# A change to a kernel

A Trainium2 kernel in Tile. Each change is traced through the code before it is run; then its result is given, and at the end why.

## The inputs

From the reference program:

~~~python
D_MODEL = 1024
BATCH = 1
SEQ = 256
DEPTH = 2
GRID_W = 64
CTX_LEN = 256
EPS = 1e-6
ROPE_BASE = 10000.0
ATTN_BLOCK = 128
A_HEADS = 4
A_DK = 128
A_DV = 128
A_WIDTH = A_HEADS * A_DK
HGRN_CHUNK = 16
B_HEADS = 4
B_HALF = 64
B_DV = 2 * B_HALF
B_WIDTH = B_HEADS * B_DV
EVEN_IN = 5 * A_WIDTH + 3 * B_WIDTH
C_HEADS = 16
C_KV_HEADS = 4
C_HEAD_DIM = 64
C_WINDOW = 128
ODD_IN = (C_HEADS + 2 * C_KV_HEADS) * C_HEAD_DIM
N_EXPERTS = 16
N_GROUPS = 4
EXPERTS_PER_GROUP = N_EXPERTS // N_GROUPS
TOP_K = 2
D_EXPERT = 1024
MOE_BLOCK = 128
N_EVEN = (DEPTH + 1) // 2
N_ODD = DEPTH // 2
F32 = jnp.float32
DEPTH_2 = 1
F_GROUP_W = 128
F_WIDTH = D_MODEL // 2
F_GROUPS = F_WIDTH // F_GROUP_W
D_INNER = (3 * D_MODEL) // 2
SSD_HEAD_DIM = 64
SSD_HEADS = D_INNER // SSD_HEAD_DIM
SSD_GROUPS = 4
D_STATE = 128
CONV_W = 3
CHUNK = 128
CONV_CH = D_INNER + 2 * SSD_GROUPS * D_STATE
N_BRANCH = 2
P_IN = F_WIDTH + D_INNER + CONV_CH + 2 * SSD_HEADS + N_BRANCH * D_MODEL
EC_FACTOR = 2
def setup_inputs(seed=0):
    out = dict(first_inputs(seed))
    for name, value in second_inputs(seed + 1).items():
        if name != "x":
            out[name + "_2"] = value
    return out
def setup_inputs(seed=0):
    import zlib
    import numpy as np
    out = dict(_drawn_inputs(seed))
    spreads = {}
    factors = {'hgrn_lb_logits': 3.872,
     'hgrn_onorm_g': 3.215,
     'swa_sink': 8.0,
     'norm_ffn_post_2': 4.029,
     'd_skip_2': 2.953}
    for name, (base, spread) in spreads.items():
        noise = np.random.default_rng([zlib.crc32(name.encode()), seed]).standard_normal(out[name].shape)
        drawn = base * np.exp(spread * noise) if base else spread * noise
        out[name] = __import__('jax').numpy.asarray(drawn.astype(out[name].dtype))
    for name, factor in factors.items():
        out[name] = (out[name] * factor).astype(out[name].dtype)
    return out
~~~

## The kernel

This version passes the check below. Parts that the changes do not touch are left out, as marked.

~~~python
import math
from contextlib import ExitStack
import concourse.bass as bass
import concourse.tile as tile
from concourse import mybir
F = mybir.dt.float32
FR = mybir.dt.float32r
BF = mybir.dt.bfloat16
I32 = mybir.dt.int32
U8 = mybir.dt.uint8
AF = mybir.ActivationFunctionType
OP = mybir.AluOpType
AX = mybir.AxisListType
D = 1024
KT = 8
# ... lines 16 to 18 left out
        self.off, self.n, self.parts = {}, 0, []
    def add(self, name, a):
        a = a.reshape(128, -1)
        self.off[name] = (self.n, a.shape[1])
        self.n += a.shape[1]
        self.parts.append(a)
    def array(self):
        import numpy as np
        return np.ascontiguousarray(np.concatenate(self.parts, axis=1).astype(np.float32, copy=False))
def pack_params(inp):
# ... lines 29 to 32 left out
    def rep(v):
        v = np.asarray(v).reshape(1, -1)
        return np.broadcast_to(v, (128, v.shape[1]))
# ... lines 36 to 65 left out
def pack_consts():
    import numpy as np
    f = np.float32
    i = np.arange(128)
    p = Pack()
    p.add("id", np.eye(128))
# ... lines 72 to 79 left out
    t = np.arange(256)
    inv = (f(1.0) / (f(10000.0) ** (np.arange(0, 32, 2, dtype=f) / f(32)))).astype(f)
# ... lines 82 to 91 left out
    q = np.arange(256)
# ... lines 93 to 104 left out
    p.add("sln", (-np.sin(th) * s).reshape(2, 128, 256).transpose(1, 0, 2))
    p.add("e24", (i[:, None] % 32 == np.arange(24)[None, :]) & (i[:, None] < 96))
    p.add("stk", ((i[:, None] % 32) == np.arange(16)[None, :]))
    p.add("grp", i[:, None] == 32 * np.arange(4)[None, :])
    p.add("e16", np.broadcast_to(np.arange(16), (128, 16)))
    p.add("d4", np.broadcast_to(4 - np.arange(4), (128, 4)))
    lane = i[:, None] + 128 * np.arange(4)[None, :]
# ... lines 112 to 118 stand in the diff
    out = {}
    for part, names in CONST_PARTS.items():
        q = Pack()
        for n in names:
            o, w = p.off[n]
            i = list(p.off).index(n)
            q.add(n, p.parts[i])
        out[part] = q
    return out
CONST_PARTS = {
    "con": ["id", "e24", "trif", "trib", "stk", "grp", "e16", "d4", "lane", "slot32"],
    "tmp": ["mnegf", "mnegb", "band", "tris"],
    "iota": ["iota"],
# ... lines 132 to 138 stand in the diff
    i = np.arange(128)
    m = np.zeros((128, 7, 128), np.float32)
    for l in range(7):
        h = 1 << l
        m[:, l] = (i[:, None] // (2 * h) == i[None, :] // (2 * h)) & (i[:, None] // h != i[None, :] // h)
    return m.reshape(128, 896)
# ... lines 145 to 150 left out
class Weights:
    def __init__(self, tiles, per):
        self.tiles, self.per = tiles, per
    def __call__(self, k, i, j):
        return self.tiles[k // self.per][:, k % self.per, i:j]
class Ahead:
    def __init__(self, k, W, seq):
        self.k, self.W, self.seq, self.w, self.next = k, W, list(seq), {}, None
    def prepare(self):
        self.next = None
        if self.seq and self.seq[0]:
# ... lines 162 to 164 left out
            self.next = self.k.parts(self.w[c0], m)
    def take(self, h, n):
        while self.seq[0] is None:
            self.seq.pop(0)
        if self.next is None:
# ... lines 170 to 174 left out
class K:
    def __init__(self, tc, A, poff, coff, probe, stop):
        self.tc, self.nc, self.A = tc, tc.nc, A
# ... lines 178 to 184 left out
    def C(self, name):
        if name == "ones":
            return self.ones
        for part, off in self.coff.items():
            if name in off:
                o, n = off[name]
                return self.cons[part][:, o:o + n]
    def load_const(self, part, tile, eng=None):
        n = sum(w for _, w in self.coff[part].values())
        (eng or self.nc.scalar).dma_start(tile[:, :n], self.A[part])
        self.cons[part] = tile
    def ps(self, n=512, name="ps"):
        t = self.psum.tile([128, 512], F, name="ps")
        return t[:, :n] if n != 512 else t
    def phase(self, n4, n3, n2, nw=0, keep=False):
        self.end_phase(keep)
        self.nphase += 1
        pool = lambda on, w, n, side: on.enter_context(
            self.tc.tile_pool(name=f"work{w}_{self.nphase}", bufs=n, side=side))
# ... lines 204 to 231 left out
    def u4(self, name="u4"):
        return self.big[1024].tile([128, 1024], F, tag="u4", name=name)
    def u3(self, name="u3"):
        return self.big[768].tile([128, 768], F, tag="u3", name=name)
    def u2(self, name="u2"):
        return self.big[512].tile([128, 512], F, tag="u2", name=name)
    def x4(self, name="x"):
        return self.xp.tile([128, 1024], F, tag="x", name=name)
    def sm(self, n, dt=F, name="sm"):
        w = 32 if n <= 32 else 64 if n <= 64 else 128
        return self.smalls[w].tile([128, n], dt, tag=f"s{w}", name=name)
    def keep(self, n, name, dt=F):
        return self.const.tile([128, n], dt, name=name)
    def mm(self, out, lhsT, rhs, start, stop):
        self.nc.tensor.matmul(out, lhsT, rhs, start=start, stop=stop)
    def tr(self, out, in_):
        self.nc.tensor.transpose(out, in_, self.C("id"))
    def copy(self, out, in_, eng=None):
        if eng is None:
            self.flip ^= 1
            eng = "v" if self.flip else "s"
        if eng == "v":
            self.nc.vector.tensor_copy(out, in_)
        else:
            self.nc.scalar.activation(out, in_, AF.Copy)
    def ts(self, out, a, s1, s2=None, op0=OP.mult, op1=None):
        if s2 is None:
            self.nc.vector.tensor_scalar(out, a, s1, None, op0=op0)
        else:
            self.nc.vector.tensor_scalar(out, a, s1, s2, op0=op0, op1=op1 or OP.add)
    def tt(self, out, a, b, op):
        self.nc.vector.tensor_tensor(out, a, b, op=op)
    def mul(self, out, a, b):
        self.tt(out, a, b, OP.mult)
    def add(self, out, a, b):
        self.tt(out, a, b, OP.add)
    def stt(self, out, a, s, b, op0, op1):
        self.nc.vector.scalar_tensor_tensor(out, a, s, b, op0=op0, op1=op1)
    def act(self, out, in_, f, **kw):
        self.nc.scalar.activation(out, in_, f, **kw)
# ... lines 272 to 276 left out
        tiles = []
# ... lines 278 to 284 left out
        tiles = []
# ... lines 286 to 323 left out
    def square(self, acc, views, j, nt, scale=None, eng=None):
# ... lines 325 to 335 left out
        for b in range(n // 128):
            self.nc.tensor.matmul(acc[32 * b:32 * b + 32, 0:128], self.C("ones")[:, 0:32],
                                  s[:, b * 128:(b + 1) * 128], start=(j == 0), stop=(j == nt - 1),
                                  tile_position=(0, 32 * b))
# ... lines 340 to 347 left out
    def rms_steps(self, cols, width, acc=None):
        n = sum(t.shape[-1] for t in cols[0])
        if acc is None:
            acc = self.ps(128)
# ... lines 352 to 366 left out
        self.act(t, c, AF.Exp, scale=-1.0)
        self.ts(t, t, 1.0, op0=OP.add)
# ... lines 369 to 372 left out
        for _ in self.gemv_steps(*a):
            pass
    def gemv_steps(self, src, cs, bias, modT, chunks):
        for n in chunks:
            w = self.wcols(src, n * 512)
            pg = self.ps(128)
            for kt in range(KT):
                for g in range(4):
                    self.nc.tensor.matmul(pg[32 * g:32 * g + 32, :], cs[:, kt, :],
                                          w(kt, g * 128, (g + 1) * 128),
                                          start=(kt == 0), stop=(kt == KT - 1),
                                          tile_position=(0, 32 * g))
# ... lines 385 to 404 left out
        for kt in range(KT):
# ... lines 406 to 415 left out
    def stat_add(self, st, h, b, v):
# ... lines 417 to 422 left out
        if i == 1:
            for j in range(2):
                x = self.u2("xT").rearrange("p (k n) -> p k n", k=2)
                self.copy(x, st["tp"][j])
                for k in range(2):
                    m = 4 * h + 2 * j + k
                    g = 32 * (m % 4)
                    self.nc.tensor.matmul(st["raw"][g:g + 32, 256 * q:256 * q + 256], st["ra"][:, q, m, :], x[:, k],
                                          start=(m < 4 and q == 0), stop=(m >= 4), tile_position=(0, g),
                                          skip_group_check=True)
    def logits(self, st):
        nb = 2 * st["n"]
        r = self.token_rms(st["s"])
        kr = self.keep(nb, "rtok")
# ... lines 437 to 449 left out
    def token_squares(self, v, scale=1.0):
# ... lines 451 to 469 left out
    def normed(self, X, diag, a, c, out):
        for m in range(KT):
# ... lines 472 to 474 left out
            hi, lo, v = out(m)
# ... lines 476 to 481 left out
    def pieces(self, t, n):
        return [t[:, 1024 // n * j:1024 // n * (j + 1)] for j in range(n)]
# ... lines 484 to 489 left out
    def shift_rows(self, S, i, t=None):
# ... lines 491 to 494 left out
    def normmod(self, parts, A, S, rp=None):
# ... lines 496 to 498 left out
        per = 1024 // n
# ... lines 500 to 509 left out
    def first_norm(self, parts, cs, mod):
        acc = self.ps(128)
# ... lines 512 to 521 left out
        A = self.keep(16, "a0").rearrange("p (k i) -> p k i", i=2)
        h = [[], []]
        for half in range(2):
# ... lines 525 to 530 left out
            for j in (4 * half, 4 * half + 2):
# ... lines 532 to 539 left out
                hi, lo = (self.u4(n).rearrange("p (k n) -> p k n", k=2) for n in ("hh", "hl"))
# ... lines 541 to 566 left out
        live = [s if isinstance(s, tuple) else (s, 1) for s in streams]
# ... lines 568 to 581 left out
    def even(self, hT, fill):
# ... lines 583 to 587 left out
        first = {"fwd": 512, "bwd": 1024, "q": 0, "v": 1536, "aq": 2560, "ak": 3072, "av": 3584, "g": 2048}
# ... lines 589 to 679 left out
        on = self.keep(1, "on_half")
# ... lines 681 to 809 left out
        acc = self.ps(128)
# ... lines 811 to 841 left out
        mx, sm = self.sm(2), self.sm(2)
# ... lines 843 to 864 left out
        at = self.u2("at")
# ... lines 866 to 933 left out
    def route_steps(self, p, nb, l, after_counts=None):
# ... lines 935 to 938 left out
        self.act(aff, p, AF.Exp, scale=-1.0)
        self.ts(aff, aff, 1.0, op0=OP.add)
# ... lines 941 to 973 left out
        self.oh = (oh1, oh2)
        out = self.keep(6 * nb, f"rt{l}").rearrange("p (j b) -> p j b", j=6)
        e16 = self.C("e16").unsqueeze(1).to_broadcast([128, nb, 16])
        for k, oh in enumerate((oh1, oh2)):
            self.total(oh, pre, nb, out[:, 2 + k])
        def rest():
# ... lines 980 to 982 left out
            ws = self.sm(nb)
# ... lines 984 to 987 left out
    def moe0(self, X, htok, srow, kr, lg, modT):
        nc, A = self.nc, self.A
        self.load_const("iota", self.u2("ciota"))
        h2d = self.dram.tile([640, 1024], F, name="h2d")
# ... lines 992 to 1012 left out
        e, r, wt = rt[:, 0:2], rt[:, 2:4], rt[:, 4:6]
# ... lines 1014 to 1034 left out
        self.ts(ov, r, 127.5, op0=OP.is_gt)
        Wg, Wu, Wd = A["moe_w_gate"][0], A["moe_w_up"][0], A["moe_w_down"][0]
        w = self.wrows(Wg[0])
        ready = [self.wparts(w, kt) for kt in range(READY)]
        def add(b, f, t):
            if b % 2 == 0:
                self.shift_rows(modT[:, 40:48, :], b // 2, t)
            self.mul(f, f, t)
            self.add(X[b], X[b], f)
        self.overflow(0, 512, 128, rt, cnt, ov, lambda: h2d, add)
        last = 15 * 128
        pos = self.keep(8, "pos0").rearrange("p (k b) -> p k b", k=2)
# ... lines 1047 to 1049 left out
        self.ts(posi, pos, float(last), op0=OP.min)
# ... lines 1051 to 1055 left out
        xT = self.t8(xg[0])
# ... lines 1057 to 1072 left out
        ys, held = {}, []
# ... lines 1074 to 1080 left out
        def weights():
            self.ring2_end()
            held.extend(self.wtile(2, 1024) for _ in range(3))
            p = self.ps()
            for b in range(4):
                o, u = self.sm(128), self.sm(128)
                self.ts(o, iota, pos[:, 0, b:b + 1], wt[:, 0, b:b + 1], OP.is_equal, OP.mult)
                self.ts(u, iota, pos[:, 1, b:b + 1], wt[:, 1, b:b + 1], OP.is_equal, OP.mult)
                self.add(o, o, u)
                self.tr(p[:, b * 128:(b + 1) * 128], o)
            self.copy(held[2][:, 1, 0:512], p, "s")
        py, nxt = None, {}
        for x in range(16):
# ... lines 1094 to 1105 left out
            if x < 15:
                xT = nxt["x"]
# ... lines 1108 to 1139 left out
    def overflow(self, l, T, C, rt, cnt, ov, store_h, add):
        nc, tc, A = self.nc, self.tc, self.A
# ... lines 1142 to 1148 left out
        with tc.If(most > C):
            h2d = store_h()
# ... lines 1151 to 1157 left out
            ow = self.dram.tile([ns + 1024, 1], F, name=f"ow{l}")
# ... lines 1159 to 1166 left out
            tgt, tr = v(self.sm(2 * nb)), v(self.sm(2 * nb))
# ... lines 1168 to 1177 left out
            for k in range(2):
                for b in range(nb):
                    at = bass.IndirectOffsetOnAxis(ap=ti[:, k, b:b + 1], axis=0)
                    nc.gpsimd.indirect_dma_start(out=otok, out_offset=at, in_=tki[:, b:b + 1], in_offset=None)
                    at = bass.IndirectOffsetOnAxis(ap=ti[:, k, b:b + 1], axis=0)
                    nc.gpsimd.indirect_dma_start(out=ow, out_offset=at, in_=rt[:, 4 + k, b:b + 1], in_offset=None)
            Wg, Wu, Wd = A["moe_w_gate"][l], A["moe_w_up"][l], A["moe_w_down"][l]
            ix, wx = self.keep(1, f"ix{l}", I32), self.keep(1, f"wx{l}")
            xg, hT = self.u4("xgo"), self.u4("hTo").rearrange("p (k n) -> p k n", k=8)
            xT = self.u4("xTo").rearrange("p (k n) -> p k n", k=8)
            wb = [self.u4("wo") for _ in range(2)]
            pb = [self.ps() for _ in range(4)]
            with tc.For_i(0, 16) as e:
                ne = nc.values_load(ci[0:1, bass.ds(e, 1)], min_val=0, max_val=T)
                for r in range(NB):
                    with tc.If(ne > C + 128 * r):
                        s0 = e * (NB * 128) + r * 128
# ... lines 1195 to 1225 left out
    def split(self, w, hi, lo):
        self.act(hi.bitcast(FR), w, AF.Copy)
        self.tt(lo.bitcast(FR), w, hi, OP.subtract)
    def halves(self, views, name):
        n = views[0].shape[-1]
        per, new = (3, self.u3) if len(views) == 12 else (1024 // n, self.u4)
        hs, ls = [], []
        for j in range(0, len(views), per):
            hi, lo = new(name + "h"), new(name + "l")
# ... lines 1235 to 1240 left out
    def parts(self, w, m):
        hi, lo = (self.u4(t).rearrange("p (k n) -> p k n", k=8) for t in ("hi", "lo"))
# ... lines 1243 to 1245 left out
    def proj3s(self, hl, h, n):
        hi, lo = hl
        p = self.ps(n)
        for kt in range(KT):
# ... lines 1250 to 1252 left out
    def rows_product(self, src, nk, x):
        acc = [self.ps() for _ in range(4)]
        for k in range(nk):
# ... lines 1256 to 1258 left out
            hi, lo = self.u4("hi"), self.u4("lo")
# ... lines 1260 to 1268 left out
    def rows_product_tok(self, src, nk, x):
        acc = [[self.ps(), self.ps()] for _ in range(2)]
        for k in range(nk):
# ... lines 1272 to 1274 left out
            hi, lo = self.u4("hi"), self.u4("lo")
# ... lines 1276 to 1283 left out
    def t8(self, x):
        hi, lo = (self.u4(n).rearrange("p (k n) -> p k n", k=8) for n in ("xh", "xl"))
# ... lines 1286 to 1292 left out
    def wparts(self, w, kt):
        hi, lo = self.u4("hi"), self.u4("lo")
        self.split(w(kt, 0, 1024), hi, lo)
        return hi, lo
    def product(self, x, w, inside={}, ready=()):
        p = [self.ps() for _ in range(2)]
        for kt in range(KT):
            hi, lo = ready[kt] if kt < len(ready) else self.wparts(w, kt)
# ... lines 1301 to 1307 left out
    def odd(self, hp, start, context, fill):
        nc, A = self.nc, self.A
# ... lines 1310 to 1316 left out
        def project():
# ... lines 1318 to 1331 left out
            for b in range(4):
                p = self.ps(256)
                for kt in range(KT):
                    for j, (x, u) in enumerate(((0, 0), (0, 1), (1, 0))):
                        self.mm(p, hp[x][kt][:, b * 128:(b + 1) * 128], wv[u][kt // 4][:, kt % 4, :].bitcast(FR),
                                kt == 0 and j == 0, kt == KT - 1 and j == 2)
# ... lines 1338 to 1340 left out
                v.append(t[:, b % 2, :])
# ... lines 1342 to 1345 left out
        def query(j, p):
# ... lines 1347 to 1350 left out
            made.append(j)
# ... lines 1352 to 1354 left out
        def rotate():
# ... lines 1356 to 1362 left out
            for m in range(2):
# ... lines 1364 to 1366 left out
                for j in range(2):
# ... lines 1368 to 1371 left out
                    kd.append(k)
                    yield None
            yield from queries(range(FIRST, 8))
        def attend(i, b):
            r = slice(64 * i, 64 * i + 64)
            c = slice(b * 128, (b + 1) * 128)
            for j in range(8):
# ... lines 1379 to 1390 left out
                self.act(Pm, s, AF.Exp, scale=0.125, bias=mx, accum_out=sm[:, 0:1])
                self.act(sm[:, 1:2], mx, AF.Exp, bias=sk[:, h:h + 1])
# ... lines 1393 to 1399 left out
                for n in range(4):
                    self.tr(pt[:, n * 128:(n + 1) * 128], Pm[:, n * 128:(n + 1) * 128])
                at = self.u2("at")
                self.copy(at, pt, "s")
                yield None
                for n in range(4):
                    nc.tensor.matmul(po[j][0][r, c], v[n][:, (h // 4) * 64:(h // 4) * 64 + 64],
                                     at[:, n * 128:(n + 1) * 128], start=(n == 0), stop=(n == 3),
                                     tile_position=(0, 64 * i))
# ... lines 1409 to 1412 left out
                    self.copy(Y[j // 2][:, j % 2, :], po[j][0])
                yield None
        def slowly():
            for i, _ in enumerate(fill):
                yield None
                for _ in range(PACE[i % 2]):
# ... lines 1419 to 1442 stand in the diff
                p = self.ps()
                for k in range(4):
                    kt = 4 * j + k
                    for b in range(2):
                        self.mm(p[:, k * 128:(k + 1) * 128], htok[b][:, kt * 128:(kt + 1) * 128],
                                oh[:, b * 128:(b + 1) * 128], b == 0, b == 1)
                for k in range(4):
                    kt = 4 * j + k
                    v, a, c = p[:, k * 128:(k + 1) * 128], gain[:, kt, 0:1], shift[:, kt, 0:1]
                    if k % 2:
                        self.act(xT[g][:, kt, :], v, AF.Identity, scale=a, bias=c)
# ... lines 1454 to 1465 stand in the diff
        def silu(x, p):
            s[x] = self.u2("sgs")[:, :n]
            self.act(s[x], p, AF.Silu)
        def down(hT, w):
            py = self.ps(n)
            for ft in range(8):
                g, j = ft // nj, ft % nj
                for dg in range(G):
                    self.nc.tensor.matmul(py[dg * S:(dg + 1) * S, :],
                                          hT[:, j * 128 + g * S:j * 128 + (g + 1) * S],
# ... lines 1476 to 1505 stand in the diff
            for j in range(nj):
                self.tr(pt[:, j * 128:(j + 1) * 128], s[x][:, j * 128:(j + 1) * 128])
            hT = self.u2("hTs")
            self.copy(hT[:, :n], pt)
# ... lines 1510 to 1525 stand in the diff
        rest()
        e, r, wt = rt[:, 0:2], rt[:, 2:4], rt[:, 4:6]
        ov = self.keep(4, "ov1").rearrange("p (k b) -> p k b", k=2)
        self.ts(ov, r, 63.5, op0=OP.is_gt)
# ... lines 1530 to 1557 stand in the diff
                self.ring2_end()
                self.fill_big = {**base, **{w: own.enter_context(self.tc.tile_pool(name=f"fill{w}", bufs=n, side="right"))
                                            for w, n in ((1024, FILL[2]), (768, FILL[3]))}}
            if x >= FILL[0]:
                self.big = self.fill_big
                for _ in range(FILL[1] if x < 16 else 1000):
                    next(fill, None)
                self.big = base
        gate = self.u2("gate")
        for j in range(2):
            p = self.ps()
# ... lines 1569 to 1583 stand in the diff
                self.shift_rows(modT[:, 40:48, :], 0, t)
            self.mul(f, f, t)
            for h in range(2):
                self.add(acc[b][h], acc[b][h], f[:, 512 * h:512 * h + 512])
        self.big = self.fill_big
        self.overflow(1, 256, 64, rt, cnt, ov, store_h, add)
        self.big = base
        return acc, own.close
# ... lines 1592 to 1601 left out
    def conv_silu(self, out, p, ch, rows):
        n = 256 // rows
        u = self.u2("cu")[:, :256]
        self.act(u, p, AF.Identity, scale=self.cw[:, 1, ch:ch + 1], bias=self.cb[:, ch:ch + 1])
# ... lines 1606 to 1618 left out
    def to_tok(self, t, n, name):
        o = (self.u3 if n == 3 else self.u4)(name).rearrange("p (b n) -> p b n", b=2)
        for b in range(2):
            p = self.ps(n * 128)
            for m in range(n):
                self.tr(p[:, m * 128:(m + 1) * 128], t[:, m, b * 128:(b + 1) * 128])
            self.copy(o[:, b, :], p)
        return o
    def dt_part(self, hT, tag):
# ... lines 1628 to 1630 left out
        for kt in range(KT):
            self.mm(p[0:48], w(kt, 0, 48), hT[kt], kt == 0, kt == KT - 1)
# ... lines 1633 to 1641 left out
        self.ts(z, e, 2.0, op0=OP.add)
# ... lines 1643 to 1653 left out
        self.ts(v, v, 0.0, op0=OP.max)
# ... lines 1655 to 1659 left out
        for j, src in enumerate((v, e)):
            for b in range(2):
                self.nc.tensor.transpose(p[:, j * 96 + b * 48:j * 96 + b * 48 + 48],
                                         src[:, b * 128:(b + 1) * 128], self.C("id")[0:48, 0:48])
# ... lines 1664 to 1697 left out
        X = []
# ... lines 1699 to 1727 left out
    def mixer2(self, hT, hp, X, coef):
        nc, A = self.nc, self.A
# ... lines 1730 to 1827 left out
        parts = {}
        def normed(k):
            g, j = k // 3, k % 3
            if j == 0:
                hi, lo = parts[g] = [self.u3(n).rearrange("p (m n) -> p m n", m=3) for n in ("yh", "yl")]
# ... lines 1833 to 1843 left out
        ps = drive(prod)
# ... lines 1845 to 1877 left out
    def scan_group(self, g, got):
# ... lines 1879 to 1890 left out
        first = [True] * 4
        for d in range(2):
# ... lines 1893 to 1895 left out
            for h0 in (0, 3):
# ... lines 1897 to 1909 left out
                for b in range(2):
                    for j in range(3):
                        hl = h0 + j
                        pr, i = hl // 2, hl % 2
                        bank = 2 * (pr // 2) + i
                        c = (pr % 2) * 256 + b * 128
                        nc.tensor.matmul(pd[pr // 2][64 * i:64 * i + 64, c:c + 128],
                                         xd[:, b, hl * 64:hl * 64 + 64], E[:, b, j],
                                         start=first[bank], stop=(d == 1), tile_position=(0, 64 * i),
                                         skip_group_check=True)
# ... lines 1920 to 1930 left out
        for pr in range(3):
            v = yt[:, pr, :]
            po, pe = self.ps(), self.ps()
            for d in range(2):
                self.mm(pe[:, d * 256:d * 256 + 256], self.selp[0:96, 3 * g + pr].rearrange("p i q -> p (i q)"),
                        ac3[0:96, d, :], True, True)
                for b in range(2):
                    o = slice(d * 256 + b * 128, d * 256 + b * 128 + 128)
# ... lines 1939 to 1949 left out
    def post(self, X, mix, corow, scale=1.0):
        n = len(mix[0])
        s = self.token_squares(mix, scale)
        t = [self.pieces(self.u4("pt"), n) for _ in range(2)]
        X = [self.pieces(x, n) for x in X]
        co = self.pieces(corow, n)
# ... lines 1956 to 1963 left out
    def moe2(self, X, kr, p, gain, shift, fill):
        nc, A = self.nc, self.A
# ... lines 1966 to 1969 left out
        self.tt(aff, n3(p), mx.unsqueeze(2).to_broadcast([128, 2, 16]), OP.subtract)
# ... lines 1971 to 1974 left out
        self.mul(aff, aff, s.unsqueeze(2).to_broadcast([128, 2, 16]))
        pa = self.ps(256)
        for b in range(2):
            self.nc.tensor.transpose(pa[0:16, b * 128:(b + 1) * 128], aff[:, b, :], self.C("id"))
        at, wk = self.u2("eat")[0:16, 0:256], self.u2("ewk")[0:16, 0:256]
        self.copy(at, pa[0:16], "v")
        self.copy(wk, pa[0:16], "v")
        for _ in range(4):
# ... lines 1983 to 1985 left out
        self.tt(wk, wk, at, OP.not_equal)
        pm = self.ps(32)
        for b in range(2):
            self.nc.tensor.transpose(pm[:, b * 16:(b + 1) * 16], wk[:, b * 128:(b + 1) * 128],
                                     self.C("id")[0:16, 0:16])
        M = self.sm(32, BF, name="Mb").rearrange("p (b n) -> p b n", n=16)
# ... lines 1992 to 1994 left out
        pre, _ = self.counts(M, 2, 2)
        self.ts(pre, pre, 64.0, op0=OP.add)
# ... lines 1997 to 1999 left out
        slot = self.C("slot32")
        def onehot(j):
            t = self.u2("oh")
            for b in range(2):
                self.tt(t[:, b * 128:(b + 1) * 128].rearrange("p (e s) -> p e s", e=4),
                        slot.unsqueeze(1).to_broadcast([128, 4, 32]),
                        pre[:, b, 4 * j:4 * j + 4].unsqueeze(2).to_broadcast([128, 4, 32]), OP.is_equal)
                self.ts(t[:, b * 128:(b + 1) * 128], t[:, b * 128:(b + 1) * 128], kr[:, b:b + 1])
            return t
        def onehotw(x):
            t = self.u2("ow")
            for b in range(2):
                self.ts(t[:, b * 128:(b + 1) * 128].rearrange("p (e s) -> p e s", e=4),
# ... lines 2013 to 2020 stand in the diff
        self.const = pool("const", 1)
        self.smalls = {w: pool(f"small{w}", b) for w, b in ((32, 24), (64, 10), (128, 4))}
        self.ring = pool("ring", RING)
        self.xp = pool("xp", 4)
        self.psum = pool("psum", 8, space=bass.MemoryType.PSUM)
        self.dram = pool("dram", 1, space=bass.MemoryType.DRAM)
        self.phase(*PHASES["even"])
        self.par = self.const.tile([128, A["par"].shape[1]], F, name="par")
        nc.scalar.dma_start(self.par, A["par"])
        parts = self.load_x()
        self.cons = {}
        self.load_const("con", self.const.tile([128, A["con"].shape[1]], F, name="con"))
# ... lines 2033 to 2038 left out
        if self.stop == "moe1":
            drive(self.late_consts())
        if self.stop == "moe1":
            self.gemv(A["ada_w"][1], cs, self.P("adab1"), mod1, range(12))
            return self.run1(self.load_tokens())
        hT = self.first_norm(parts, cs, mod0)
        def fill(got):
# ... lines 2046 to 2048 left out
        YT = self.even(hT, fill)
        ws = [self.wcols(A["even_w_out"][0], c) for c in (0, 512)]
        X = self.load_tokens()
        a1, s1 = self.coef(mod0, self.P("nffn0"), 4, "a1"), mod0[:, 24:32, :]
        st = self.stat(2, self.router_w(A["router_w"]), a1, s1)
        arow, srow = {}, []
        htok = [self.u4("htok") for _ in range(4)]
        def rows(h):
            for i in range(2):
                arow[i, h] = self.row_half(a1[:, 4 * h:4 * h + 4, i:i + 1], self.u2("arow"))
                if h:
                    srow.append(self.shift_rows(s1, i))
        def done(h, b, v):
            self.stat_add(st, h, b, v)
            nc.gpsimd.tensor_tensor(htok[b][:, 512 * h:512 * h + 512], v, arow[b // 2, h], op=OP.mult)
        self.out_proj(ws, YT, X, mod0, rows, done)
        kr, lg = self.logits(st)
        self.phase(*PHASES["moe0"], keep=True)
        finish = self.moe0(X, htok, srow, kr, lg, mod0)
        if self.stop == "moe0":
# ... lines 2069 to 2074 left out
    def late_consts(self):
        nc, A = self.nc, self.A
        t = self.u4("cmask")
        nc.sync.dma_start(t[:, 0:896], A["msk"])
        self.load_const("rope", self.u4("crope"), nc.sync)
# ... lines 2080 to 2082 left out
        self.load_const("tmp", self.u4("ctmp"), nc.sync)
# ... lines 2084 to 2092 left out
        nc.vector.tensor_copy(self.idb, self.C("id"))
        self.bandb = self.keep(512, "bandb", BF).rearrange("p (b n) -> p b n", b=2)
        nc.vector.tensor_copy(self.bandb, self.C("band").rearrange("p (b n) -> p b n", b=2))
    def run1(self, X, finish=None):
        tc, nc, A = self.tc, self.nc, self.A
        s = [self.sm(4).rearrange("p (b h) -> p b h", h=2) for _ in range(2)]
        if finish:
            drive(finish(0, s[0]))
        self.phase(*PHASES["odd"])
        self.load_const("rope", self.u4("crope"))
# ... lines 2103 to 2105 left out
        H = [[self.u4(n).rearrange("p (k n) -> p k n", k=2) for _ in range(4)] for n in ("hh", "hl")]
        def part(q):
            Xq = X[2 * q:2 * q + 2]
            if not finish:
                for b in range(2):
                    for h in range(2):
                        v = Xq[b][:, 512 * h:512 * h + 512]
                        self.act(self.u2("sq"), v, AF.Square, accum_out=s[q][:, b, h:h + 1])
# ... lines 2114 to 2116 left out
            c = slice(256 * q, 256 * q + 256)
# ... lines 2118 to 2120 left out
        hp = [[t[:, k].bitcast(FR) for t in x for k in range(2)] for x in H]
        YT = self.odd(hp, part(0), part(1), self.gemv_steps(A["w_mod_2"][0], self.cs2, self.P("adab2"), mod2, range(12)))
        ws = [self.wcols(A["odd_w_out"][0], c) for c in (0, 512)]
        a3, s3 = self.coef(mod1, self.P("nffn1"), 4, "a3"), mod1[:, 24:32, :]
        st = self.stat(1, self.router_w(A["router_w"]), a3, s3)
        X = X[0:2]
        self.out_proj(ws, YT, X, mod1, lambda h: None, lambda h, b, v: self.stat_add(st, h, b, v))
# ... lines 2128 to 2134 stand in the diff
                t = self.x4("dump")
                for h in range(2):
                    self.copy(t[:, 512 * h:512 * h + 512], acc[b][h])
                self.nc.gpsimd.dma_start(self.probe["x"][b * 128:(b + 1) * 128], t)
            return close()
        s = self.token_squares(acc)
        X = [self.x4("xt") for _ in range(2)]
        xp, fp = [self.pieces(t, 2) for t in X], self.pieces(self.frow, 2)
        for h in range(2):
            for b in range(2):
                self.mul(xp[b][h], acc[b][h], fp[h])
# ... lines 2146 to 2157 left out
        self.phase(*PHASES["mix2"])
        a5 = self.coef(mod2, self.P("norm_mix_pre"), 1, "a5")
        t = [[self.u4(n).rearrange("p (k n) -> p k n", k=4) for _ in range(2)] for n in ("hTh", "hTl", "hT")]
        at = lambda m: [x[m // 4][:, m % 4] for x in t]
        drive(self.normed(X, diag, a5[:, :, 0], mod2[:, 0:8, 0], at))
        hh, hl, hT = zip(*[at(m) for m in range(KT)])
        hp = [[v.bitcast(FR) for v in x] for x in (hh, hl)]
# ... lines 2165 to 2167 left out
    def state_pool(self):
        self.end_phase()
        self.states = ExitStack()
        self.hp = self.states.enter_context(self.tc.tile_pool(name="states", bufs=4))
    def run2(self, X, mod2, hT, hp):
        tc, nc, A = self.tc, self.nc, self.A
        co = self.keep(16, "co").rearrange("p (j k) -> p j k", j=2)
        for j, (g, c) in enumerate((("norm_mix_post", 16), ("norm_ffn_post", 40))):
# ... lines 2176 to 2181 left out
        kr, lg = self.logits(st)
        self.end_states()
        self.phase(*PHASES["moe2"])
        row = []
        def fill(x):
            if x == 2:
                row.append(self.shift_rows(co[:, 1].unsqueeze(2), 0, self.x4("crow")))
        acc = self.moe2(X, kr, lg, a6, s6, fill)
        out = self.probe["x"] if self.probe else self.A["out"]
        for j, b in self.post(X, acc, row[0]):
            if j % 2:
                c = slice(256 * j - 256, 256 * j + 256)
                nc.sync.dma_start(out[b * 128:(b + 1) * 128, c], X[b][:, c])
    def load_tokens(self):
        X = [self.x4("x") for _ in range(4)]
# ... lines 2197 to 2199 left out
    def load_x(self):
        parts = []
        for q in range(2):
            X = []
            for j in range(0, KT, 4):
                t = self.x4("x").rearrange("p (k n) -> p k n", k=4)
                self.nc.sync.dma_start(t, self.A["xT"][j * 128:(j + 4) * 128, 256 * q:256 * q + 256]
                                       .rearrange("(k p) n -> p k n", p=128))
                X += [t[:, k, :] for k in range(4)]
            parts.append((X, q))
        return parts
def layouts(inp):
# ... lines 2212 to 2217 left out
    a["xT"] = np.ascontiguousarray(a["xtok"].T)
    a["x2T"] = np.ascontiguousarray(np.asarray(inp["ctx_2"])[0].T)
    for n in WEIGHTS:
        a[n] = np.ascontiguousarray(inp[n])
    return a, p.off, {part: q.off for part, q in c.items()}
WEIGHTS = ["ada_w", "even_w_in", "even_w_out", "odd_w_qkv", "odd_w_out", "router_w", "moe_w_gate",
           "moe_w_up", "moe_w_down", "w_mod_2", "w_in_2", "w_fourier_2", "w_ssd_out_2", "w_out_2",
           "w_router_2", "w_e_gate_2", "w_e_up_2", "w_e_down_2"]
RING = 7
PACE = (1, 2)
# ... lines 2228 to 2234 stand in the diff
    with ExitStack() as stack:
        k.run(stack)
        k.end_states()
def kernel(**inputs):
    import numpy as _np
    import concourse.bacc as _bacc
# ... lines 2241 to 2244 left out
    A, feed = {}, {}
    for name, a in arrays.items():
        feed[f"in_{name}_dram"] = a
        A[name] = nc.dram_tensor(f"in_{name}_dram", a.shape, _mybir.dt.from_np(a.dtype), kind="ExternalInput").ap()
    A["out"] = nc.dram_tensor("out_0_dram", (256, 1024), F, kind="ExternalOutput").ap()
# ... lines 2250 to 2254 left out
~~~

## The check

Each version is built for the chip and then run in the instruction-level simulator with its race detector on. The run must end, and the outputs must be finite and agree with the reference within bounds. A version can fail by a data race, a semaphore race, a deadlock, NaN or inf, wrong values, a read of memory that it has not written, or a refusal by the build. The simulator fills memory that was never written with NaN and refuses most reads of bytes that still belong to an earlier tile. Tile gives a tile its slot at its first write; tiles of one tag take their slots in the order in which the code first writes them, while other ready work may be reordered; a deadlock over slots is found when the kernel is built.

## Change 1, to the kernel above

~~~diff
--- before.py
+++ after.py
@@ -112,7 +112,8 @@
     p.add("lane", np.concatenate([lane, lane + 512], axis=1))
     p.add("iota", np.broadcast_to(np.arange(128), (128, 128)))
     p.add("slot32", np.broadcast_to(np.arange(32), (128, 32)))
-    p.add("slot", np.broadcast_to(np.arange(1024), (128, 1024)))
+    p.add("slot256", np.broadcast_to(np.arange(256), (128, 256)))
+    p.add("slotp", i[:, None] % 64 + 64 * np.arange(16)[None, :])
     return p
 def const_parts():
     p = pack_consts()
@@ -132,7 +133,7 @@
     "rope": ["rot", "cos", "sin", "dup"],
     "dft1": ["cs", "cl"],
     "dft2": ["sln"],
-    "slots": ["slot"],
+    "slots": ["slot256", "slotp"],
 }
 def level_masks():
     import numpy as np
@@ -1419,24 +1420,40 @@
                     yield None
         self.weave(project(), other(), rotate(), *[attend(i, b) for b in range(2) for i in range(2)], slowly())
         return self.halves([Y[j // 2][:, j % 2, :] for j in range(8)], "Y")
-    def combine(self, acc, y, owT, G, first):
+    def combine(self, acc, ys, owT, G, first):
         S, n = 128 // G, 1024 // G
-        for dg in range(G):
-            r = slice(dg * S, dg * S + S)
-            for b in range(2):
-                self.nc.tensor.matmul(acc[b][dg], owT[r, b * 128:(b + 1) * 128], y[r, :n],
-                                      start=(first and (b == 0 or G == 2)), stop=False, skip_group_check=True,
-                                      tile_position=(dg * S, 0))
-    def experts(self, htok, gain, shift, onehot, onehotw, G, Wg, Wu, Wd, fill, gate=None):
+        for b in range(2):
+            for y in ys:
+                for dg in range(G):
+                    r = slice(dg * S, dg * S + S)
+                    self.nc.tensor.matmul(acc[b][dg], owT[r, b * 128:(b + 1) * 128], y[r, :n],
+                                          start=(first and (b == 0 or G == 2)), stop=False, skip_group_check=True,
+                                          tile_position=(dg * S, 0))
+    def experts(self, htok, gain, shift, onehot, weights, G, Wg, Wu, Wd, fill, gated, acc, parts=None):
         S, n = 128 // G, 1024 // G
         nj = n // 128
-        bank = [self.ps() for _ in range(4)]
-        if G == 2:
-            acc = [bank[0:2], bank[2:4]]
-        else:
-            acc = [[p[:, b * 256:(b + 1) * 256] for p in bank] for b in range(2)]
+        per = 256 // S if parts else G
         xT, s = {}, {}
+        def group4(g):
+            oh = onehot(g)
+            xT[g] = []
+            for j in range(KT):
+                if j % 4 == 0:
+                    t = self.u4("xTs").rearrange("p (k n) -> p k n", k=4)
+                if j % 2 == 0:
+                    p = self.ps().rearrange("p (k n) -> p k n", k=2)
+                for i, (b, m) in enumerate((b, m) for b in range(2) for m in range(2)):
+                    self.mm(p[:, j % 2], parts[m][b][:, j * 128:(j + 1) * 128].bitcast(FR),
+                            oh[:, b * 256:(b + 1) * 256].bitcast(FR), i == 0, i == 3)
+                a, c = gain[:, j, 0:1], shift[:, j, 0:1]
+                if j % 2:
+                    self.act(t[:, j % 4], p[:, j % 2], AF.Identity, scale=a, bias=c)
+                else:
+                    self.ts(t[:, j % 4], p[:, j % 2], a, c, OP.mult, OP.add)
+                xT[g].append(t[:, j % 4])
         def group(g):
+            if parts:
+                return group4(g)
             oh = onehot(g)
             xT[g] = self.u4("xTs").rearrange("p (k n) -> p k n", k=8)
             for j in range(2):
@@ -1454,12 +1471,13 @@
                     else:
                         self.ts(xT[g][:, kt, :], v, a, c, OP.mult, OP.add)
         def first(x, w):
-            if x % G == 0 and x // G not in xT:
-                group(x // G)
-            p, s0 = self.ps(n), x % G * S
+            if x % per == 0 and x // per not in xT:
+                group(x // per)
+            p, s0 = self.ps(n), x % per * S
             for kt in range(KT):
+                a = xT[x // per][kt] if parts else xT[x // per][:, kt]
                 for g in range(G):
-                    self.nc.tensor.matmul(p[g * S:(g + 1) * S, :], xT[x // G][:, kt, s0:s0 + S],
+                    self.nc.tensor.matmul(p[g * S:(g + 1) * S, :], a[:, s0:s0 + S],
                                           w(kt, g * n, (g + 1) * n),
                                           start=(kt == 0), stop=(kt == KT - 1), tile_position=(0, g * S))
             return p
@@ -1476,30 +1494,15 @@
                                           w(ft, dg * n, (dg + 1) * n),
                                           start=(ft == 0), stop=(ft == 7), tile_position=(0, dg * S))
             return py
-        def weights(x):
-            ow = onehotw(x)
-            p = self.ps(256)
-            for b in range(2):
-                self.tr(p[:, b * 128:(b + 1) * 128], ow[:, b * 128:(b + 1) * 128])
-            t = self.u2("owT")
-            self.copy(t[:, :256], p)
-            return t
-        def gated(p):
-            y = self.u2("ys")
-            if gate is None:
-                self.copy(y[:, :n], p)
-            else:
-                self.mul(y[:, :n], p, gate)
-            return y
         silu(0, first(0, self.wrows(Wg[0])))
         last = None
         for x in range(16):
             if last:
-                y = gated(last[0])
+                y = gated(*last)
             p = first(x, self.wrows(Wu[x]))
             self.mul(s[x], s[x], p)
             if last:
-                self.combine(acc, y, last[1], G, x == 1 and gate is None)
+                self.combine(acc, y, last[1], G, x == 1 and not parts)
             if x < 15:
                 p = first(x + 1, self.wrows(Wg[x + 1]))
             pt = self.ps(n)
@@ -1510,16 +1513,10 @@
             if x < 15:
                 silu(x + 1, p)
             owT = weights(x)
-            if x == 0 and gate is not None:
-                for b in range(2):
-                    for h in range(2):
-                        self.nc.tensor.matmul(acc[b][h], self.C("id"), htok[b][:, 512 * h:512 * h + 512], start=True,
-                                              stop=False, skip_group_check=True)
             fill(x)
             last = down(hT, self.wrows(Wd[x])), owT
-        self.combine(acc, gated(last[0]), last[1], G, False)
+        self.combine(acc, gated(*last), last[1], G, False)
         fill(16)
-        return acc
     def moe1(self, X, kr, lg, gain, shift, modT, fill):
         nc, A = self.nc, self.A
         rt, cnt, rest = self.route(lg, 2, 1)
@@ -1530,28 +1527,55 @@
         pos = self.keep(4, "pos1").rearrange("p (k b) -> p k b", k=2)
         self.stt(pos, e, 64.0, r, OP.mult, OP.add)
         self.stt(pos, ov, -4096.0, pos, OP.mult, OP.add)
-        slot = self.C("slot")
+        bank = [self.ps() for _ in range(4)]
+        acc = [bank[0:2], bank[2:4]]
+        for b in range(2):
+            for h in range(2):
+                nc.tensor.matmul(acc[b][h], self.C("id"), X[b][:, 512 * h:512 * h + 512], start=True, stop=False,
+                                 skip_group_check=True)
+        XH, XL = [[self.x4(n) for _ in range(2)] for n in ("xh", "xl")]
+        for b in range(2):
+            for h, (u, v) in enumerate(zip(self.pieces(XH[b], 2), self.pieces(XL[b], 2))):
+                self.act(u.bitcast(FR), acc[b][h], AF.Copy, scale=kr[:, b:b + 1])
+                self.stt(v.bitcast(FR), acc[b][h], kr[:, b:b + 1], u, OP.mult, OP.subtract)
+        row = self.u4("row").rearrange("p (j n) -> p j n", j=2)
+        for j, v in enumerate((pos, wt)):
+            p = self.ps()
+            for k in range(2):
+                for b in range(2):
+                    c = 256 * k + 128 * b
+                    self.tr(p[:, c:c + 128], v[:, k, b:b + 1].to_broadcast([128, 128]))
+            self.copy(row[:, j], p)
+        slot, slotp = self.C("slot256"), self.C("slotp")
         def onehot(j):
             t = self.u2("oh")
+            at = self.sm(4).rearrange("p (k b) -> p k b", k=2)
+            self.ts(at, pos, float(-256 * j), op0=OP.add)
             for b in range(2):
-                o = t[:, b * 128:(b + 1) * 128]
-                s = slot[:, j * 128:(j + 1) * 128]
-                u = self.sm(128)
-                self.ts(o, s, pos[:, 0, b:b + 1], kr[:, b:b + 1], OP.is_equal, OP.mult)
-                self.ts(u, s, pos[:, 1, b:b + 1], kr[:, b:b + 1], OP.is_equal, OP.mult)
-                self.add(o, o, u)
+                o = t[:, b * 256:(b + 1) * 256]
+                self.ts(o.bitcast(FR), slot, at[:, 0, b:b + 1], op0=OP.is_equal)
+                self.stt(o.bitcast(FR), slot, at[:, 1, b:b + 1], o, OP.is_equal, OP.add)
             return t
-        def onehotw(x):
-            t = self.u2("ow")
-            for b in range(2):
-                o = t[:, b * 128:(b + 1) * 128]
-                s = slot[:, x * 64:(x + 1) * 64]
-                u = self.sm(64)
-                self.ts(o[:, 0:64], s, pos[:, 0, b:b + 1], wt[:, 0, b:b + 1], OP.is_equal, OP.mult)
-                self.ts(u, s, pos[:, 1, b:b + 1], wt[:, 1, b:b + 1], OP.is_equal, OP.mult)
-                self.add(o[:, 0:64], o[:, 0:64], u)
-                self.copy(o[:, 64:128], o[:, 0:64], "v")
-            return t
+        def weights(x):
+            c, t, ws = slotp[:, x:x + 1], self.u2("owk").rearrange("p (k n) -> p k n", k=2), self.sm(1)
+            for k in range(2):
+                r = row[:, :, 256 * k:256 * k + 256]
+                self.stt(t[:, k], r[:, 0], c, r[:, 1], OP.is_equal, OP.mult)
+            if x % 2 == 0:
+                self.owT = self.u2("owT").rearrange("p (k n) -> p k n", k=2)
+            o = self.owT[:, x % 2]
+            nc.vector.scalar_tensor_tensor(t[:, 0], t[:, 0], 0.0, t[:, 1], op0=OP.add, op1=OP.add, accum_out=ws)
+            self.ts(o.bitcast(FR), t[:, 0], 0.0, op0=OP.not_equal)
+            self.wslot[x] = ws
+            return o.bitcast(FR)
+        self.wslot, done = {}, []
+        def gated(p, owT):
+            t = self.u2("ys")
+            self.stt(t, p, self.wslot[len(done)], gate, OP.mult, OP.mult)
+            done.append(1)
+            hi, lo = self.u2("ysh"), self.u2("ysl")
+            self.split(t, hi, lo)
+            return hi.bitcast(FR), lo.bitcast(FR)
         base, own = self.big, ExitStack()
         def more(x):
             if x == FILL[0]:
@@ -1569,15 +1593,17 @@
             for k in range(4):
                 self.tr(p[:, k * 128:(k + 1) * 128], modT[:, 40 + 4 * j + k, 0:1].to_broadcast([128, 128]))
             self.copy(gate[64 * j:64 * j + 64], p[64 * j:64 * j + 64])
-        acc = self.experts(X, gain, shift, onehot, onehotw, 2, A["moe_w_gate"][1], A["moe_w_up"][1],
-                           A["moe_w_down"][1], more, gate)
+        self.experts(None, gain, shift, onehot, weights, 2, A["moe_w_gate"][1], A["moe_w_up"][1],
+                     A["moe_w_down"][1], more, gated, acc, (XH, XL))
         def store_h():
             h2d = self.dram.tile([384, 1024], F, name="h2d1")
             arow, srow = self.shift_rows(gain, 0), self.shift_rows(shift, 0)
             for b in range(2):
-                self.stt(X[b], X[b], kr[:, b:b + 1], arow, OP.mult, OP.mult)
-                self.add(X[b], X[b], srow)
-                nc.gpsimd.dma_start(h2d[b * 128:(b + 1) * 128, :], X[b])
+                h = self.u4("hrow")
+                self.add(h, XH[b], XL[b])
+                self.mul(h, h, arow)
+                self.add(h, h, srow)
+                nc.gpsimd.dma_start(h2d[b * 128:(b + 1) * 128, :], h)
             return h2d
         def add(b, f, t):
             if b == 0:
@@ -2013,8 +2039,23 @@
                         slot.unsqueeze(1).to_broadcast([128, 4, 32]),
                         pre[:, b, x:x + 1], sel[:, b, x:x + 1], OP.is_equal, OP.mult)
             return t
-        return self.experts(X, gain, shift, onehot, onehotw, 4, A["w_e_gate_2"][0], A["w_e_up_2"][0],
-                            A["w_e_down_2"][0], fill)
+        def weights(x):
+            ow = onehotw(x)
+            p = self.ps(256)
+            for b in range(2):
+                self.tr(p[:, b * 128:(b + 1) * 128], ow[:, b * 128:(b + 1) * 128])
+            t = self.u2("owT")
+            self.copy(t[:, :256], p)
+            return t
+        def gated(p, owT):
+            y = self.u2("ys")
+            self.copy(y[:, :256], p)
+            return [y]
+        bank = [self.ps() for _ in range(4)]
+        acc = [[p[:, b * 256:(b + 1) * 256] for p in bank] for b in range(2)]
+        self.experts(X, gain, shift, onehot, weights, 4, A["w_e_gate_2"][0], A["w_e_up_2"][0], A["w_e_down_2"][0],
+                     fill, gated, acc)
+        return acc
     def run(self, stack):
         tc, nc, A = self.tc, self.nc, self.A
         pool = lambda n, b, **k: stack.enter_context(tc.tile_pool(name=n, bufs=b, **k))
@@ -2128,7 +2169,7 @@
         kr, lg = self.logits(st)
         self.state_pool()
         self.phase(*PHASES["moe1"])
-        self.load_const("slots", self.u4("cslot"))
+        self.load_const("slots", self.u2("cslot"))
         acc, close = self.moe1(X, kr, lg, a3, s3, mod1, self.ctx2_steps(mod2))
         if self.stop == "moe1":
             for b in range(2):
@@ -2228,7 +2269,7 @@
 FIRST = 4
 READY = 3
 FILL = (3, 5, 12, 2)
-PHASES = {"even": (20, 0, 11), "moe0": (20, 0, 3, 2), "odd": (15, 0, 21), "moe1": (3, 0, 9, 7), "mix2": (13, 10, 4),
+PHASES = {"even": (20, 0, 11), "moe0": (20, 0, 3, 2), "odd": (15, 0, 21), "moe1": (3, 0, 12, 6), "mix2": (13, 10, 4),
           "moe2": (2, 0, 11, 9)}
 def body(tc, A, poff, coff, probe=None, stop=None):
     k = K(tc, A, poff, coff, probe, stop)
~~~

### Trace

1. The diff, hunk by hunk.
   - `pack_consts` and `CONST_PARTS`: "slot" (1024 wide) becomes "slot256" and "slotp" (16 wide).
   - `combine`: a list `ys`, with the b loop outermost.
   - `experts`: `acc`, `weights` and `gated` become arguments; `group4` and `per` are new.
   - The `first` hunk: the index is `x // per`, `a[:, s0:s0+S]`.
   - The experts loop: the old `weights`, `gated` and identity seed are removed.
   - `moe1`: the seed moves to the front; XH and XL go in tag "x"; `row` in u4; new one-hot, owk, owT, `ws`, ysh and ysl.
   - `store_h`: reads XH + XL and writes `hrow` in u4.
   - `moe2`: its own `weights`, `gated`, `bank` and `acc`.
   - `cslot` moves from u4 to u2, and the moe1 phase becomes (3, 0, 12, 6).

2. Constants. `n` in `load_const` is 256 + 16 = 272, which fits the 512 columns of a u2 tile. `slotp` column x on partition i is `i % 64 + 64x`. Both names are read only after `load_const("slots", ...)` in run1. `moe2` reads "slot32", which is untouched. The printed lines have no other reader of "slot".

3. Space. `ring2` tiles look like `wtile(2, 1024)`, 8 KiB each. Under that size the phases come to: even 80+22 = 102 KiB, moe0 80+6+16 = 102, odd 60+42 = 102, moe2 8+22+72 = 102, mix2 52+30+8 = 90.
   New moe1 is 12+24+48 = 84 KiB. After `ring2_end` and the fill pools (12×4 + 2×3 = 54) it is 36+54 = 90 KiB; the old figure was 84. Is 90 too much while the "states" pool is open? `state_pool` is called before moe1 and `end_states` only after mix2, so mix2 holds 90 KiB beside the same pool. The total equals one that already fits, since 92160 bytes are needed either way. Closed.

4. Tag "x", four slots. `X = X[0:2]` leaves two holders; the other two tiles have had their last use by then as far as the printed lines show. XH needs two slots and XL two. XL waits for X[0] and X[1], whose last reads in moe1 are the identity matmuls, emitted before XH and XL. `experts(None, ...)` and the new `store_h` no longer read X. No cycle there.
   XH and XL then hold all four slots until `store_h`. Would the fill generator want an x tile meanwhile? `ctx2_steps` is left out, so the line that decides is not printed. The printed `x4` callers after moe1 ("dump", "xt", "crow") come after the last reads of XH and XL. This remains an open risk.

5. u4, three slots. `row` lives until `weights(15)`; each `group4` takes two "xTs". At x = 3, `first(4, Wg)` starts group 1 and needs both tiles of group 0. Their last readers are the matmuls of `first(3, Wu)`, emitted earlier in the same iteration. At x = 7 and x = 11 it is the same, so 1 + 2 = 3 suffices. The fill and overflow use `fill_big`, with 12 slots; `store_h` needs arow, srow and two hrow, all finished before the expert loop of the overflow.

6. u2, twelve slots. Long-lived: cslot and gate. Per expert: sgs, hTs, oh, owk, ys, ysh, ysl, and owT shared by two experts. owT from x = 0 is filled in half 0, read by `combine` at x = 1, then half 1 is written and read at x = 2; a new tile comes at `weights(2)`, after that combine. Holders at once stay well below twelve, and the count rose by three for cslot, ysh and ysl.

7. PSUM slots. Four acc banks are now written before `row` and `gate`; four remain. `group4` uses one bank per pair of j, evacuated before reuse. In the loop, `gated` consumes py before `first(x, Wu)`, and the product with `s[x]` consumes that p before `first(x+1, Wg)`. `weights` in moe1 no longer needs a bank. The pressure is lower than before.

8. Accumulation flags. The seed is `start=True` over the whole 512-column bank on 128 partitions, and `combine` gets `first = (x == 1 and not parts)`, False, so the expert sums add onto X. ACT and DVE read acc in between; the PSUM page of the Trainium skill allows a synchronised read of a partial sum within a group, and reads leave the bits alone. ACT writes u and DVE reads u, so their reads of one bank are ordered.
   In `group4`, the j odd start clears bits over the half that j even has completed; the data stays and nothing adds to it again.
   For moe2, b = 0 carries start on each bank dg at x = 1 and b = 1 follows without it, finding clear bits and overwriting. The b-outer order keeps b = 0 first in every bank.

9. Row tiles. Does `combine` put two row tiles into one bank? The trip for b = 0 is hi/dg 0, hi/dg 1, lo/dg 0, lo/dg 1. acc[0][0] gets only rows 0-63 and acc[0][1] only rows 64-127. For G = 4, bank dg likewise sees only row tile 32·dg. The warning of the PSUM page about different row tiles in one bank is therefore respected.

10. Gather values. `at = pos - 256j`; for expert 5, r = 10: pos = 330, j = 1, at = 74. `first(5)` uses s0 = 5 % 4 · 64 = 64, and column 74 is row 10. An overflowed pos is at most 1023 + 255 − 4096, negative, matching nothing. The matmul sums hi and lo over b: i = 0 starts and i = 3 stops. XH is FR-rounded acc·kr and XL the remainder, so the split keeps precision. kr is applied once, in XH and XL, and the one-hot no longer carries it.

11. Scatter values. `row[:, 0, 256k + 128b + t]` is pos of token t in block b, choice k, on every partition; `row[:, 1]` is wt in the same layout. The transpose moves values, so `is_equal` compares integers. For x = 5 on partition 74, c = 10 + 320 = 330, which matches that token. t[:, 0] + t[:, 1] has at most one nonzero per slot, so the sum `ws` is that weight, and the `not_equal` mask is 1 there. Partitions 10 and 74 agree, as the two halves of y carry the same slots. Empty slots give ws = 0 and mask 0.
    In `gated`, `len(done)` is 0 at iteration 1 and 15 at the final call, matching the expert of `last`. The product y·ws·gate is split to FR hi and lo, and an exact 0/1 matrix scatters it: the same sum as before.

12. Operand legality. `stt(t, p, ws, gate)` has one PSUM tensor and one SBUF tensor. The FR operands (oh, XH, XL, owT, ysh, ysl) are all written through `bitcast(FR)`. `scalar_tensor_tensor(..., accum_out=ws)` with op1 add into an fp32 tile is not printed elsewhere; the Trainium skill describes accumulator outputs on VectorE, but does not name this instruction among those that give one. `AF.Copy` with `scale=kr[...]` is an SBUF pointer scale, which ACTIVATE takes. Both are small build risks that the printed code cannot settle.

13. `store_h` and the tail. `XH + XL`, times arow, plus srow, equals the old X·kr·arow + srow; XH and XL are never overwritten before it. `acc` no longer comes from `experts`, and both callers hold their own. moe2 keeps `first = True` at x = 1 and n = 256 in `self.copy(y[:, :256], p)`.

14. Weighing. No printed line yields a certain fault. The residual risks are an x tile in the unprinted fill, and the accumulator output on `scalar_tensor_tensor`. The riskiest new access is the reuse of X's slots by XL, closed by the identity matmuls being X's last readers and being emitted before XL's first write. The forecast is a pass.

Verdict before the run: it passes the check (chance of passing: 77 in 100).

### Result

The version passed the check. It also gave the right result on a Trainium2 chip.

## Why change 1 passed

A near version deadlocked:

~~~text
DeadlockException: Deadlock detected!
Tile srow_15865 (needed by I-15863, BassTileConditionalBlock from kernel.py::1150) is waiting for a slot of tag 'u4' of pool 'fill1024' (bufs=9); only 1 of that tag's slots is held (by srow_15608), but this control-flow block can't start until as many are free as its body uses.
Tile w_16927 (needed by I-16928, InstDMACopy from kernel.py::282) is waiting for a slot of tag 'w' (without tag= or offset=, a tile's tag is its name) of pool 'ring' (bufs=7); all of that tag's slots are held by w_16578, w_16580, w_16626, w_16628, w_16749, w_16751, w_16925.
[cut]
~~~

From that version to this one (the hunks that bear on the fault; 3 others are left out):

~~~diff
--- before.py
+++ after.py
@@ -1534,8 +1534,9 @@
                 nc.tensor.matmul(acc[b][h], self.C("id"), X[b][:, 512 * h:512 * h + 512], start=True, stop=False,
                                  skip_group_check=True)
-        XH = [self.x4("xh") for _ in range(2)]
+        XH, XL = [[self.x4(n) for _ in range(2)] for n in ("xh", "xl")]
         for b in range(2):
-            self.act(XH[b].bitcast(FR), X[b], AF.Copy, scale=kr[:, b:b + 1])
-            self.stt(X[b].bitcast(FR), X[b], kr[:, b:b + 1], XH[b], OP.mult, OP.subtract)
+            for h, (u, v) in enumerate(zip(self.pieces(XH[b], 2), self.pieces(XL[b], 2))):
+                self.act(u.bitcast(FR), acc[b][h], AF.Copy, scale=kr[:, b:b + 1])
+                self.stt(v.bitcast(FR), acc[b][h], kr[:, b:b + 1], u, OP.mult, OP.subtract)
         row = self.u4("row").rearrange("p (j n) -> p j n", j=2)
         for j, v in enumerate((pos, wt)):
@@ -1598,5 +1601,5 @@
             for b in range(2):
                 h = self.u4("hrow")
-                self.add(h, XH[b], X[b])
+                self.add(h, XH[b], XL[b])
                 self.mul(h, h, arow)
                 self.add(h, h, srow)
@@ -2266,6 +2269,6 @@
 FIRST = 4
 READY = 3
-FILL = (3, 5, 9, 2)
-PHASES = {"even": (20, 0, 11), "moe0": (20, 0, 3, 2), "odd": (15, 0, 21), "moe1": (5, 0, 13, 5), "mix2": (13, 10, 4),
+FILL = (3, 5, 12, 2)
+PHASES = {"even": (20, 0, 11), "moe0": (20, 0, 3, 2), "odd": (15, 0, 21), "moe1": (3, 0, 12, 6), "mix2": (13, 10, 4),
           "moe2": (2, 0, 11, 9)}
 def body(tc, A, poff, coff, probe=None, stop=None):
~~~

The easiest place to break is the overflow block of `moe1`. The rule comes from the message: a control-flow block "can't start until as many are free as its body uses". The near version's `fill1024` pool had 9 slots, and one was held by `srow_15608`, leaving 8.

Line 1150 in the message is `with tc.If(most > C)`, as counted with the one line that the first hunk adds. The printed part of its body calls for nine u4 tiles: `arow`, `srow`, two `hrow`, `xgo`, `hTo`, `xTo` and two `wo`. The exact total the builder counted is not printed. `hrow` is new in this change, because the old `store_h` worked in place in X. The full `w` ring is likely a consequence of the block that could not start.

`FILL = (3, 5, 12, 2)` keeps it right: its third number sizes that pool, so 11 slots stay free beside one held. The space is paid for by moe1 at (3, 0, 12, 6): 36 KiB of work tiles plus 54 KiB of fill pools is 90 KiB, which mix2 also uses.

Tag "x" also holds. XH and XL need four slots, and the splits read `acc[b][h]`, so the identity matmuls are the last printed reads of X.

The trace in hindsight. The forecast was right. Step 5 reached the deciding place but closed it by "all finished before the expert loop"; that is not the builder's test, which counts the slots of the whole body before the block starts.

Step 4, repeated in step 14: "XL waits for X[0] and X[1]". The first writes run XH[0], XL[0], XH[1], XL[1], so with two slots free the waiting tiles are XH[1] and XL[1].

Step 6 lists `oh` per expert; in moe1 `onehot` runs once per group of four experts.

Step 9: "acc[0][0] gets only rows 0-63" holds inside `combine` only; the seed matmul uses all 128 rows.

The pass settles the doubts of step 12 about `accum_out` and the pointer scale, and of step 4 about an x tile in the fill. Step 4 rested on the left-out `ctx2_steps`.

To carry over. When a change adds tiles inside a Tile conditional block, count the tiles of that tag in the whole body, not only those live together, when judging the pool's free slots at the block's start, since tiles that die early in the body may still count.
